# A change to a kernel

A Trainium2 kernel in Tile. Each change is traced through the code before it is run; then its result is given, and at the end why.

## The inputs

From the reference program:

~~~python
D_MODEL = 1024
BATCH = 1
SEQ = 256
DEPTH = 1
F32 = jnp.float32
MEM_LEN = 256
DIFF_HEADS = 8
DIFF_HEAD_DIM = 64
DIFF_V_DIM = 2 * DIFF_HEAD_DIM
ROPE_THETA = 500000.0
ROT_DIM = DIFF_HEAD_DIM // 4
Q_BLOCK = 128
GDN_HEADS = 8
GDN_HEAD_DIM = 128
CONV_WIDTH = 4
CHUNK = 64
MEM_HEADS = 4
MEM_HEAD_DIM = D_MODEL // MEM_HEADS
N_EXPERTS = 32
TOP_K = 4
EXPERT_FF = D_MODEL
SWIGLU_LIMIT = 7.0
SWIGLU_ALPHA = 1.702
EXPERT_BLOCK = 128
DEEPNORM_ALPHA = (2 * DEPTH) ** 0.25
DEEPNORM_BETA = (8 * DEPTH) ** -0.25
DIFF_QK_W = DIFF_HEADS * 2 * DIFF_HEAD_DIM
DIFF_V_W = DIFF_HEADS * DIFF_V_DIM
GDN_W = GDN_HEADS * GDN_HEAD_DIM
IN_SPLITS = (DIFF_QK_W, DIFF_QK_W, DIFF_V_W, GDN_W, GDN_W, GDN_W, GDN_W,
             GDN_HEADS, GDN_HEADS, D_MODEL, D_MODEL)
IN_PROJ_W = 3 * DIFF_QK_W + 4 * GDN_W + 2 * GDN_HEADS + 2 * D_MODEL
kernel_name = "hybrid_diffattn_gdn_moe_deepnorm"
~~~

The reference program's inputs, by name, type and shape:

~~~text
x: float32 [1, 256, 1024]
mem: float32 [1, 256, 1024]
positions: int32 [1, 256]
w_in: float32 [1, 1024, 9232]
diff_lambda_q1: float32 [1, 64]
diff_lambda_k1: float32 [1, 64]
diff_lambda_q2: float32 [1, 64]
diff_lambda_k2: float32 [1, 64]
diff_subln_g: float32 [1, 128]
w_diff_o: float32 [1, 1024, 1024]
gdn_conv_w: float32 [1, 4, 3072]
gdn_A_log: float32 [1, 8]
gdn_dt_bias: float32 [1, 8]
gdn_norm_g: float32 [1, 128]
w_gdn_o: float32 [1, 1024, 1024]
w_mix_o: float32 [1, 1024, 1024]
ln1_g: float32 [1, 1024]
ln1_b: float32 [1, 1024]
w_cq: float32 [1, 1024, 1024]
w_ck: float32 [1, 1024, 1024]
w_cv: float32 [1, 1024, 1024]
w_co: float32 [1, 1024, 1024]
ln2_g: float32 [1, 1024]
ln2_b: float32 [1, 1024]
w_router: float32 [1, 1024, 32]
b_router: float32 [1, 32]
w_exp_in: float32 [1, 32, 1024, 2048]
b_exp_in: float32 [1, 32, 2048]
w_exp_out: float32 [1, 32, 1024, 1024]
b_exp_out: float32 [1, 32, 1024]
ln3_g: float32 [1, 1024]
ln3_b: float32 [1, 1024]
~~~

## The kernel

This version passes the check below. Parts that the changes do not touch are left out, as marked.

~~~python
import math
from contextlib import ExitStack
import numpy as np
import concourse.bacc as bacc
import concourse.bass as bass
import concourse.tile as tile
from concourse import mybir
from concourse.bass_utils import run_bass_kernel_spmd
from concourse.masks import make_identity
from concourse._compat import with_exitstack
F32 = mybir.dt.float32
F32R = mybir.dt.float32r
BF16 = mybir.dt.bfloat16
I32 = mybir.dt.int32
U32 = mybir.dt.uint32
AF = mybir.ActivationFunctionType
OP = mybir.AluOpType
AX = mybir.AxisListType
P = 128
D = 1024
T = 256
NT = T // P
KT = D // P
E = 32
CAP = 64
HD = 8
NB = (2, 3, 3)
NRING = (3, 3, 3)
NG = 2
ND = 4
DP = 8
ALPHA = 2.0 ** 0.25
LAMBDA_INIT = 0.8 - 0.6 * math.exp(0.0)
NEG = -1.0e30
BIG = 3.0e38
ROPE_THETA = 500000.0
ROT = 16
DQ, DK, DV, GQ, GK, GV, GZ, GB, GA, GTA, GTB = (
    0, 1024, 2048, 3072, 4096, 5120, 6144, 7168, 7176, 7184, 8208)
@with_exitstack
def layer_kernel(ctx, tc, a, out, dbg=None):
    nc = tc.nc
    dbg = dbg or {}
    def probe(name, src):
        if name in dbg:
            nc.sync.dma_start(dbg[name], src)
    PSUM = bass.MemoryType.PSUM
    left, right = ExitStack(), ExitStack()
    def pool(stack, name, bufs=1, side="left"):
        return stack.enter_context(tc.tile_pool(name=name, bufs=bufs, side=side, reuse_waits="tile"))
    stP = ExitStack()
    pg = stP.enter_context(tc.tile_pool(name="pg", bufs=NB[0], space=PSUM))
    pj = stP.enter_context(tc.tile_pool(name="pj", bufs=NB[1], space=PSUM))
    pp = stP.enter_context(tc.tile_pool(name="pp", bufs=NB[2], space=PSUM))
    keep = pool(ctx, "keep")
    ring = pool(ctx, "ring", bufs=NRING[0])
    def gbank(name):
        return pg.tile([P, 512], F32, tag="pg", name=name)
    def jbank(name):
        return pj.tile([P, 512], F32, tag="pj", name=name)
    def bank(name):
        return pp.tile([P, 512], F32, tag="pp", name=name)
    def v4(ps):
        return ps.rearrange("p (u c) -> p u c", u=4)
    def v2(ps, n=2):
        return ps.rearrange("p (u c) -> p u c", u=2)
# ... lines 67 to 75 left out
    def wchunk(view, name, parts=1):
        w = ring.tile([P, 8, 512], F32, tag="ring", name=name)
        n = 512 // parts
        for c in range(0, 512, n):
            nc.sync.dma_start(w[:, :, c:c + n], view[:, :, c:c + n])
        return w
    def sq(name, half):
        return a[name][0].rearrange("(k p) n -> p k n", p=P)[:, :, half * 512:half * 512 + 512]
    def split_load(dst, src, name):
        h, l = dst
        raw = ring.tile([P, KT, T], F32, tag="ring", name=name + "raw")
        for q in range(2):
            ks = slice(4 * q, 4 * q + 4)
            nc.sync.dma_start(raw[:, ks], src[:, ks])
            if q == 0 and name == "xT":
                nc.sync.dma_start(feat, a["feat"])
        for q in range(2):
            ks = slice(4 * q, 4 * q + 4)
# ... lines 94 to 96 left out
    def hl_tile(p, tag, name):
        t = p.tile([P, 2, 8, T], F32R, tag=tag, name=name)
        return t[:, 0], t[:, 1]
    feat = wk.tile([P, 8 * 16 + 96 + 2], F32, name="feat")
# ... lines 101 to 103 left out
    rows = tp.tile([P, 16 + 256], F32, tag="u", name="rows")
    alog, dtb = rows[:, 0:8], rows[:, 8:16]
    lamv = rows[:, 16:272].rearrange("p (i d) -> p i d", i=4)
    posi = wk.tile([P, NT], I32, name="posi")
    xT = hl_tile(A0, "xT", "xT")
    xraw = split_load(xT, a["xT"], "xT")
    ws0 = [wchunk(w_in[0], "w_g00", 2)]
    nc.sync.dma_start(rows, a["rows"].to_broadcast([P, 16 + 256]))
    nc.sync.dma_start(posi, a["positions"].rearrange("o (t p) -> p (o t)", p=P))
    upper = wk.tile([P, P], F32, name="upper")
    nc.sync.dma_start(upper, a["masks"][:, 0:P])
    msk = mk.tile([P, 3 * P + 7 * 32], F32, name="msk")
    nc.sync.dma_start(msk, a["masks"][:, P:])
    ident = keep.tile([P, P], F32, name="ident")
    make_identity(nc, ident)
    iota_s = keep.tile([P, T], F32, name="iota_s")
    nc.gpsimd.iota(iota_s, pattern=[[1, T]], base=0, channel_multiplier=0,
                   allow_small_or_imprecise_dtypes=True)
    Gt = keep.tile([P, NT, E], F32, name="Gt")
    posm = keep.tile([P, NT, E], F32, name="posm")
    cnt_i = keep.tile([1, E], I32, name="cnt_i")
    ones = wk.tile([P, P], F32, name="ones")
    nc.gpsimd.memset(ones, 1.0)
    def rsqrt(p, v, n, tag, steps=3):
        h = p.tile([P, n], I32, tag=tag + "h", name=tag + "h")
        nc.vector.tensor_scalar(h, v.bitcast(I32), 1, None, op0=OP.arith_shift_right)
        s = p.tile([P, n], I32, tag=tag + "s", name=tag + "s")
        nc.vector.tensor_scalar(s, h, -1.0, float(0x5F3759DF), op0=OP.mult, op1=OP.add)
        y = s.bitcast(F32)
        t = p.tile([P, n], F32, tag=tag + "t", name=tag + "t")
        r = p.tile([P, n], F32, tag=tag + "r", name=tag + "r")
# ... lines 135 to 143 left out
    abT = tp.tile([16, T], F32, tag="th", name="abT")
# ... lines 145 to 148 left out
    ab = wk.tile([P, NT, 16], F32, name="ab")
    nc.vector.tensor_copy(ab, ps_ab2[:, 0:32].rearrange("p (t n) -> p t n", t=NT))
    nc.vector.tensor_scalar(convw, convw, 0.5, None, op0=OP.mult)
    def split(raw, shape, name):
        h = hl.tile(shape, F32R, tag="wh", name=name + "h")
        l = hl.tile(shape, F32R, tag="wl", name=name + "l")
        nc.scalar.activation(h, raw, AF.Copy)
        nc.vector.tensor_tensor(l, raw, h, op=OP.subtract)
        return h, l
    def proj_fm(ps, src, w, cb, name):
        h, l = split(w[:, :, cb * P:(cb + 1) * P], [P, KT, P], f"{name}{cb}")
        for k in range(KT):
            nc.tensor.matmul(ps, h[:, k, :], src[0][:, k, :], start=k == 0, stop=False)
            nc.tensor.matmul(ps, h[:, k, :], src[1][:, k, :], start=False, stop=False)
            nc.tensor.matmul(ps, l[:, k, :], src[0][:, k, :], start=False, stop=k == KT - 1)
# ... lines 164 to 177 left out
    def fm_chunk(src, view, name, half, done):
        w = wchunk(view, f"w_{name}{half}")
        def part(pr):
            ps = jbank(f"ps_{name}{half}{pr}")
            for j in range(2):
                proj_fm(ps[:, j * T:(j + 1) * T], src, w, pr * 2 + j, f"w{name}{half}")
            j0 = half * 4 + pr * 2
            done(slice(j0, j0 + 2), v2(ps))
        return [lambda: part(0), lambda: part(1)]
    def fm_pairs(src, view, name, done):
        for half in range(2):
            for part in fm_chunk(src, view(half), name, half, done):
                part()
    def gate_chunk(c):
        i, half = c // 2, c % 2
        return fm_chunk(xT, w_in[14 + c], f"gt{i}", half, lambda js, ps: nc.scalar.activation(
            gates[i][:, js, :], ps, AF.Tanh, scale=0.5))
    goT = hl_tile(A0, "goT", "goT")
    gates = [A0.tile([P, 8, T], F32, tag=f"gate{i}", name=f"gate{i}") for i in range(2)]
# ... lines 197 to 199 left out
    def split_evac(dst, hs, ts, ps, scale, name):
        h, l = dst[0][:, hs, ts], dst[1][:, hs, ts]
        nc.scalar.activation(h, ps, AF.Copy, scale=scale)
        nc.vector.scalar_tensor_tensor(l, ps, scale, h, op0=OP.mult, op1=OP.subtract)
    B32 = [slice(32 * b, 32 * b + 32) for b in range(4)]
    def cmask(i):
        return msk[:, None, 3 * P + 32 * i:3 * P + 32 * i + 32].to_broadcast([P, 4, 32])
    def c4(ps):
        return ps[:, 0:128].rearrange("p (u c) -> p u c", u=4)
    def turn(dst, src):
        nc.vector.transpose(dst.rearrange("p u c -> p (u c)"), src.rearrange("p u c -> p (u c)"))
    def diag(ps, l, r):
        for u in range(4):
            for b in range(4):
                nc.tensor.matmul(ps[B32[b], u * 32:u * 32 + 32], l[B32[b], u, :], r[B32[b], u, :],
                                 start=True, stop=True, tile_position=(32 * b, 32 * b))
    units = [(hl_, c) for hl_ in range(2) for c in range(2)]
    marks = []
    def gdn_proj(g, extra=()):
        res = []
        ws = [ws0.pop() if ws0 else wchunk(w_in[2 * g], f"w_g{g}0"), wchunk(w_in[2 * g + 1], f"w_g{g}1")]
        for i in range(3):
            dst = gp.tile([P, 2, T], F32, tag="qkv"[i] + "T", bufs=2, name=f"{'qkv'[i]}T{g}")
            u = tp.tile([P, 2, T], F32, tag="u", name=f"u{g}{i}")
# ... lines 224 to 235 left out
            th = tp.tile([P, 2, T], F32, tag="th", name=f"th{g}{i}")
# ... lines 237 to 241 left out
        zs = gp.tile([P, NT, 2 * P], F32, tag="zs", bufs=2, name=f"zs{g}")
# ... lines 243 to 248 left out
    def gdn_chain(g, QT, KTt, VT, zs):
        H = [2 * g, 2 * g + 1]
        Hs = slice(2 * g, 2 * g + 2)
        ps_n = gbank(f"ps_n{g}")
        for i, src in enumerate((QT, KTt)):
            s2 = tp.tile([P, 2, T], F32, tag="th", name=f"s2_{i}{g}")
# ... lines 255 to 260 left out
        ss = gp.tile([P, 2, NT, 2], F32, tag="ss", name=f"ss{g}")
# ... lines 262 to 265 left out
        bk = gp.tile([P, NT, 2], F32, tag="bk", name=f"bk{g}")
        nc.vector.tensor_tensor(bk, beta[:, :, Hs], rk, op=OP.mult)
        bk2 = gp.tile([P, NT, 2], F32, tag="bk2", name=f"bk2{g}")
        nc.vector.tensor_tensor(bk2, bk, rk, op=OP.mult)
        nbkg = gp.tile([P, 2], F32, tag="nbkg", name=f"nbkg{g}")
        nc.vector.scalar_tensor_tensor(nbkg, bk2[:, 1, :], -1.0, eG[:, 1, Hs], op0=OP.mult, op1=OP.mult)
        psT = gbank(f"psT{g}")
        for u, (hh, c) in enumerate(units):
            gcol = gdec[:, c, H[hh]:H[hh] + 1]
            sl = psT[:, u * P:(u + 1) * P]
            nc.tensor.matmul(sl, gcol.to_broadcast([P, P]), upper, start=True, stop=False)
            nc.tensor.matmul(sl, identb, m_decT, start=False, stop=True)
        qkT = gp.tile([P, 4, P], F32, tag="qkT", name=f"qkT{g}")
# ... lines 279 to 282 left out
        for u, (hh, c) in enumerate(units):
            gcol = gdec[:, c, H[hh]:H[hh] + 1]
            sl = psD[:, u * P:(u + 1) * P]
            nc.tensor.matmul(sl, gcol.to_broadcast([P, P]), upper, start=True, stop=False)
            nc.tensor.matmul(sl, identb, m_dec, start=False, stop=True)
        L = gp.tile([P, 4, P], F32, tag="L", name=f"L{g}")
# ... lines 289 to 298 left out
        Lc, Rc, Tc = (gp.tile([P, 4, 32], F32, tag=n, name=f"{n}{g}") for n in ("Lc", "Rc", "Tc"))
        for b in range(4):
            if b % 2:
                nc.vector.tensor_copy(Lc[B32[b]], L[B32[b], :, B32[b]])
            else:
                nc.scalar.activation(Lc[B32[b]], L[B32[b], :, B32[b]], AF.Copy)
        turn(Rc, Lc)
# ... lines 306 to 309 left out
        R = gp.tile([P, 4, P], F32, tag="R", name=f"R{g}")
# ... lines 311 to 314 left out
        kx = gp.tile([P, 4, P], F32, tag="kx", name=f"kx{g}")
        for u, (hh, c) in enumerate(units):
            s = eGl[:, 0, H[hh]:H[hh] + 1] if c == 0 else nbkg[:, hh:hh + 1]
            nc.scalar.activation(kx[:, u, :], ps_k[:, u * P:(u + 1) * P], AF.Copy, scale=s)
        ps_v = gbank(f"ps_v{g}")
        for u, (hh, c) in enumerate(units):
            nc.tensor.transpose(ps_v[:, u * P:(u + 1) * P], VT[:, hh, c * P:(c + 1) * P], ident)
        vb = gp.tile([P, 4, P], F32, tag="vb", name=f"vb{g}")
# ... lines 323 to 330 left out
        for n in range(4):
            p1 = gbank(f"p1_{g}_{n}")
            diag(p1, Lc, Rc)
            W = gp.tile([P, 4, 32], F32, tag="W", name=f"W{g}_{n}")
# ... lines 335 to 346 left out
        W = gp.tile([P, 4, 32], F32, tag="W", name=f"W{g}_4")
# ... lines 348 to 361 left out
        T6 = gp.tile([P, 4, 64], F32, tag="T6", name=f"T6{g}")[0:64]
# ... lines 363 to 365 left out
        W6 = gp.tile([P, 4, 64], F32, tag="W6", name=f"W6{g}")[0:64]
# ... lines 367 to 371 left out
        go = gp.tile([P, NT, 2, P], F32, tag="go", name=f"go{g}")
# ... lines 373 to 378 left out
        vw = gp.tile([P, 4, P], F32, tag="vw", name=f"vw{g}")
# ... lines 380 to 386 left out
        S = gp.tile([P, 2, P], F32, tag="T6", name=f"S{g}")
# ... lines 388 to 397 left out
        v1 = gp.tile([P, 2, P], F32, tag="W6", name=f"v1{g}")
# ... lines 399 to 407 left out
        gss = gp.tile([P, NT, 2], F32, tag="gss", name=f"gss{g}")
        for c in range(NT):
            for hh in range(2):
                j = tp.tile([P, P], F32, tag="same", bufs=1, name=f"gj{g}{c}{hh}")
                nc.scalar.activation(j, go[:, c, hh, :], AF.Square, accum_out=gss[:, c, hh:hh + 1])
        rq2 = gp.tile([P, NT, 2], F32, tag="rq2", name=f"rq2{g}")
# ... lines 414 to 417 left out
        gsc = gp.tile([P, NT, 2], F32, tag="gsc", name=f"gsc{g}")
# ... lines 419 to 428 left out
    def diff_v(g2):
        w = wchunk(w_in[12 + g2], f"w_dv{g2}")
        dv = dp.tile([P, NT, 512], F32, tag="dv", bufs=1, name=f"dv{g2}")
        pss = proj_tm(xT, w, 0, 512, f"dv{g2}")
        for t in range(NT):
            nc.scalar.activation(dv[:, t], pss[t], AF.Copy)
        return dv
    def diff_qk(g):
        w = wchunk(w_in[8 + g], f"w_d{g}")
        dT = dp.tile([P, 4, T], F32, tag="dT", bufs=1, name=f"dT{g}")
        pss = proj_tm(xT, w, 0, 512, f"d{g}")
        for t in range(NT):
            nm = f"d{g}{t}"
            tok = dp.tile([P, 512], F32, tag="tok", name="tok" + nm)
            nc.scalar.activation(tok, pss[t], AF.Copy)
            v = tok.rearrange("p (g d) -> p g d", d=64)
            t1, t2 = v[:, :, 0:8], v[:, :, 8:16]
            cb = cos[:, t, None, :].to_broadcast([P, 8, 8])
            sb = sin[:, t, None, :].to_broadcast([P, 8, 8])
            r4 = dp.tile([P, 4, 8, 8], F32, tag="r4", bufs=1, name="r4" + nm)
            nc.vector.tensor_tensor(r4[:, 0], t1, cb, op=OP.mult)
# ... lines 450 to 461 left out
    def diff_attn(g, dT, dv):
        do = dp.tile([P, NT, 2, P], F32, tag="do", bufs=1, name=f"do{g}")
        dss = dp.tile([P, NT, 2], F32, tag="dss", bufs=1, name=f"dss{g}")
        for hh in range(2):
            h = 2 * g + hh
            ex = dp.tile([P, 2, 2, T], F32, tag="ex", name=f"ex{h}")
            mx = dp.tile([P, 2, 2], F32, tag="mx", name=f"mx{h}")
            se = dp.tile([P, 2, 2], F32, tag="se", name=f"se{h}")
            for c in range(2):
                ps = bank(f"ps_s{h}{c}")
                rows = slice(c * 64, c * 64 + 64)
                q, k = dT[rows, hh], dT[rows, 2 + hh]
                nc.tensor.matmul(ps[:, 0:P], q[:, 0:P], k[:, 0:P], start=True, stop=False)
                nc.tensor.matmul(ps[:, 0:P], identb, m_causal, start=False, stop=True)
# ... lines 476 to 494 left out
            pT = dp.tile([P, 3, P], F32, tag="pT", name=f"pT{h}")
# ... lines 496 to 501 left out
            for t in range(NT):
                j = tp.tile([P, P], F32, tag="same", bufs=1, name=f"dj{h}{t}")
# ... lines 504 to 514 left out
    with tc.issue_after(marks[1].ins), tc.issue_after(marks[0].ins):
        beta = wk.tile([P, NT, HD], F32, name="beta")
        gdec = wk.tile([P, NT, HD], F32, name="gdec")
# ... lines 518 to 520 left out
        spx = wk.tile([P, NT, HD], F32, name="spx")
        spa = wk.tile([P, NT, HD], F32, name="spa")
        spu = wk.tile([P, NT, HD], F32, name="spu")
        nc.vector.tensor_tensor(spx, ab[:, :, 8:16], dtb[:, None, :].to_broadcast([P, NT, HD]), op=OP.add)
        nc.vector.tensor_scalar(spa, spx, -1.0, None, op0=OP.mult)
        nc.vector.tensor_tensor(spa, spa, spx, op=OP.min)
# ... lines 527 to 534 left out
        nc.vector.scalar_tensor_tensor(gdec, spx, 0.0, gdec, op0=OP.max, op1=OP.add)
        nc.vector.scalar_tensor_tensor(gdec, gdec, -1.0, alog[:, None, :].to_broadcast([P, NT, HD]),
                                       op0=OP.mult, op1=OP.mult)
        ps_c = gbank("ps_c")
# ... lines 539 to 541 left out
        Gc = wk.tile([P, NT, HD], F32, name="Gc")
        Gn = wk.tile([P, NT, HD], F32, name="Gn")
        eG = wk.tile([P, NT, HD], F32, name="eG")
        eGl = wk.tile([P, NT, HD], F32, name="eGl")
# ... lines 546 to 551 left out
        identb = wk.tile([P, P], BF16, name="identb")
        nc.scalar.activation(identb, ident, AF.Copy)
        addm = wk.tile([P, 3, P], BF16, name="addm")
# ... lines 555 to 557 left out
        lprod = tp.tile([P, 2, 64], F32, tag="th", name="lprod")
        nc.vector.tensor_tensor(lprod[:, 0, :], lamv[:, 0, :], lamv[:, 1, :], op=OP.mult)
        nc.vector.tensor_tensor(lprod[:, 1, :], lamv[:, 2, :], lamv[:, 3, :], op=OP.mult)
        lsum = wk.tile([P, 2], F32, name="lsum")
        nc.vector.tensor_reduce(lsum, lprod, axis=AX.X, op=OP.add)
        nc.scalar.activation(lsum, lsum, AF.Exp)
        nlam = wk.tile([P, 1], F32, name="nlam")
# ... lines 565 to 567 left out
        posf = wk.tile([P, NT], F32, name="posf")
        nc.vector.tensor_copy(posf, posi)
        invf = np.power(np.float32(ROPE_THETA), -np.arange(0, ROT, 2, dtype=np.float32) / np.float32(ROT))
        ang = wk.tile([P, NT, 8], F32, name="ang")
        for i in range(8):
            nc.vector.tensor_scalar(ang[:, :, i], posf, float(invf[i]), None, op0=OP.mult)
        rr = wk.tile([P, NT, 8], F32, name="rr")
        rn = wk.tile([P, NT, 8], F32, name="rn")
        MAGIC = 12582912.0
        TWO_PI = 2.0 * math.pi
# ... lines 578 to 588 left out
        PI_LO = 3.1415925
        nc.vector.tensor_scalar(rr, rr, PI_LO, -PI_LO, op0=OP.min, op1=OP.max)
        nc.vector.tensor_scalar(rn, rn, PI_LO, -PI_LO, op0=OP.min, op1=OP.max)
        sin = wk.tile([P, NT, 8], F32, name="sin")
        cos = wk.tile([P, NT, 8], F32, name="cos")
# ... lines 594 to 596 left out
    for g in range(4):
# ... lines 598 to 602 left out
        if g < 3:
            cur = gdn_proj(g + 1, gate_chunk(g) if g < NG else ())
    for c in range(NG, 4):
        for part in gate_chunk(c):
# ... lines 607 to 614 left out
    def load_ln(name, p, tag):
        gb = p.tile([P, 2, D], F32, tag=tag, bufs=1, name=name + "_gb")
        nc.gpsimd.dma_start(gb[:, 0], a[name + "_g"].to_broadcast([P, D]))
        nc.gpsimd.dma_start(gb[:, 1], a[name + "_b"].to_broadcast([P, D]))
        return gb
    memT = hl_tile(mp_, "memT", "memT")
    xt = mp_.tile([P, NT, D], F32, tag="xt", name="xt")
    nc.gpsimd.dma_start(xt, a["x"][0].rearrange("(t p) d -> p t d", p=P))
    wr = mp_.tile([P, KT, E], F32, name="wr")
    br = mp_.tile([P, E], F32, name="br")
    wrs = mp_.tile([P, 2, E], F32, name="wrs")
    wrb = mp_.tile([P, KT, E], F32, name="wrb")
    lsum = mp_.tile([P, E], F32, name="lsum_r")
    lshift = mp_.tile([P, E], F32, name="lshift")
    lgx = mp_.tile([P, NT, E + 4], F32, name="lgx")
    m8 = mp_.tile([P, NT, 8], F32, name="m8")
    Mk = mp_.tile([P, NT, E], F32, name="Mk")
    rest = mp_.tile([P, NT, E + 4], F32, name="rest")
    nm = mp_.tile([P, NT], F32, name="nm")
    s4 = mp_.tile([P, NT], F32, name="s4")
    mT = hl_tile(mq_, "mT", "mT")
    mkT = mq_.tile([P, 8, T], F32, name="mkT")
    ln1 = load_ln("ln1", mq_, "ln")
    def merge_a(js, ps):
        nc.vector.scalar_tensor_tensor(gates[0][:, js, :], gates[0][:, js, :], 1.0, ps, op0=OP.add, op1=OP.mult)
    def merge_b(js, ps):
        g0, g1 = gates[0][:, js, :], gates[1][:, js, :]
        nc.vector.scalar_tensor_tensor(g1, g1, 1.0, ps, op0=OP.add, op1=OP.mult)
        nc.vector.tensor_tensor(g0, g0, g1, op=OP.add)
        split_evac(mT, js, slice(0, T), g0, 0.5, "mT")
# ... lines 645 to 648 left out
    ring2 = pool(ctx, "ring2", bufs=NRING[1])
    x2 = late.tile([P, NT, D], F32, name="x2")
    acc = late.tile([P, NT, D], F32, name="acc")
    ln2T = late.tile([P, KT, 2], F32, name="ln2T")
    nc.gpsimd.dma_start(ln2T, a["ln2_T"])
    def moments(p, halves, tag):
        mv = p.tile([P, NT, 2], F32, tag="ln_mv", name=tag + "_mv")
        for t in range(NT):
            nc.vector.bn_aggr(mv[:, t], halves[:, t].rearrange("p a b -> p (a b)"))
        ve = p.tile([P, NT], F32, tag="ln_ve", name=tag + "_ve")
        nc.vector.tensor_scalar(ve, mv[:, :, 1], 1e-5, None, op0=OP.add)
        rs = rsqrt(p, ve, NT, "ln")
        nb = p.tile([P, NT], F32, tag="ln_nb", name=tag + "_nb")
        nc.vector.scalar_tensor_tensor(nb, mv[:, :, 0], -1.0, rs, op0=OP.mult, op1=OP.mult)
        return rs, nb
    def residual(src, wname, res, dst, done=None):
        st = wk.tile([P, NT, 2, 6], F32, tag="ln_st", name=wname + "st")
# ... lines 666 to 677 left out
    def turned(src, half, done):
        for t in range(NT):
            ps = bank(f"ps_turn{t}")
            for u in range(4):
                k = half * 4 + u
                nc.tensor.transpose(ps[:, u * P:(u + 1) * P], src[:, t, k * P:(k + 1) * P], ident)
            done(slice(half * 4, half * 4 + 4), slice(t * P, (t + 1) * P), v4(ps))
# ... lines 685 to 695 left out
    mv_ = mq_.tile([P, NT, D], F32, tag="ln", name="mv_")
# ... lines 697 to 704 left out
    b1 = late.tile([3 * E, 2 * D], BF16, name="b1")
    sel3 = late.tile([3 * E, E], BF16, name="sel3")
    braw = ring2.tile([3 * E, 2 * D], F32, tag="ring2", name="braw")
    for i in range(3):
        rows = slice(i * E, (i + 1) * E)
        nc.gpsimd.dma_start(braw[rows, :], a["b_exp_in"][0])
        nc.scalar.activation(sel3[rows, :], ident[rows, rows], AF.Copy)
    nc.scalar.activation(b1, braw, AF.Copy)
    for i in (1, 2):
        for j in range(i, 3):
            rows = slice(j * E, (j + 1) * E)
            nc.vector.tensor_tensor(braw[rows, :], braw[rows, :], b1[rows, :], op=OP.subtract)
            nc.scalar.activation(b1[rows, :], braw[rows, :], AF.Copy)
    nc.gpsimd.dma_start(wr, a["w_router"][0].rearrange("(k p) e -> p k e", p=P))
    nc.gpsimd.dma_start(br, a["b_router"].to_broadcast([P, E]))
    nc.vector.tensor_tensor(wrb, wr, ln2T[:, :, 1:2].to_broadcast([P, KT, E]), op=OP.mult)
    nc.vector.tensor_tensor(wr, wr, ln2T[:, :, 0:1].to_broadcast([P, KT, E]), op=OP.mult)
    nc.vector.tensor_reduce(wrs[:, 0], wr.rearrange("p k e -> p e k"), axis=AX.X, op=OP.add)
    nc.vector.tensor_reduce(wrs[:, 1], wrb.rearrange("p k e -> p e k"), axis=AX.X, op=OP.add)
# ... lines 724 to 728 left out
    cqT = mp_.tile([P, 8, T], F32, tag="xt", name="cqT")
    coT = hl_tile(mp_, "memT", "coT")
    def cross(h):
# ... lines 732 to 736 left out
        mx = tp.tile([P, 2], F32, tag="cmx", name=f"cmx{h}")
        se = tp.tile([P, 2], F32, tag="cse", name=f"cse{h}")
        ex = tp.tile([P, 2, T], F32, tag="u", name=f"cex{h}")
# ... lines 740 to 751 left out
        pT = tp.tile([P, 2, T], F32, tag="th", name=f"cpT{h}")
# ... lines 753 to 766 left out
    x2T = mp_.tile([P, 8, T], F32, tag="xt", name="x2T")
    ps_lg = [gbank(f"ps_lg{t}") for t in range(NT)]
    def router(half):
        turned(x2, half, lambda ks, ts, ps: nc.scalar.activation(x2T[:, ks, ts], ps, AF.Copy))
        for t in range(NT):
            for k in range(half * 4, half * 4 + 4):
                nc.tensor.matmul(ps_lg[t][:, 0:E], x2T[:, k, t * P:(t + 1) * P], wr[:, k, :], start=k == 0,
                                 stop=k == KT - 1)
# ... lines 775 to 803 left out
    nc.vector.reciprocal(s4, s4)
    nc.vector.tensor_tensor(Gt, Gt, s4[:, :, None].to_broadcast([P, NT, E]), op=OP.mult)
    nc.vector.tensor_copy(cnt_i, ps[0:1, 128:128 + E])
    probe("Gt", Gt)
# ... lines 808 to 811 left out
    pg = ctx.enter_context(tc.tile_pool(name="pg2", bufs=2, space=PSUM))
    pp = ctx.enter_context(tc.tile_pool(name="pp2", bufs=4, space=PSUM))
    px = ctx.enter_context(tc.tile_pool(name="px2", bufs=2, space=PSUM))
    stE = ExitStack()
    md = pool(stE, "md", bufs=2, side="right")
    ring3 = pool(ctx, "ring3")
    RINGS = [(ring2, "ring2")] * 3 + [(ring, "ring"), (ring3, "r0"), (ring3, "r1"), (ring, "ring"), (ring, "ring"),
                                      (ring3, "r2"), (ring3, "r3")]
    nslot, last = [0], [None]
    def slot(shape, name):
        p, tag = RINGS[nslot[0] % len(RINGS)]
        nslot[0] += 1
        return p.tile(shape, F32, tag=tag, name=name)
    def fetch(dst, view):
        with tc.issue_after(last[0].ins) if last[0] and nslot[0] <= len(RINGS) else ExitStack():
            last[0] = nc.sync.dma_start(dst, view)
    def echunk(shape, view, name, parts=1):
        w = slot(shape, name)
        r = shape[1] // parts
        for k in range(0, shape[1], r):
            fetch(w[:, k:k + r], view[:, k:k + r])
        return w
    w1v = a["w_exp_in"][0].rearrange("e (c k p) n -> e c p k n", k=2, p=P)
    w2v = a["w_exp_out"][0].rearrange("e (c k p) n -> e c p k n", k=4, p=P)
    def w1_views(e):
        return [([P, 2, 2 * D], w1v[e, c]) for c in range(4)]
    def w2_views(e):
        return [([P, 4, D], w2v[e, c]) for c in range(2)]
    BRANCH = (mybir.EngineType.PE, mybir.EngineType.DVE, mybir.EngineType.Activation)
    class Main:
        n, J, W = CAP, 2, 512
        def gate(self, name):
            return gbank(name)
        def bank(self, name):
            return bank(name)
        def tile(self, name):
            return md.tile([P, self.W], F32, tag="h", bufs=3, name=name)
    class Extra(Main):
        n, J, W = 32, 4, 256
        def gate(self, name):
            return px.tile([P, 512], F32, tag="px", name=name)
        bank = gate
        def tile(self, name):
            return md.tile([P, self.W], F32, tag="hx", bufs=3, name=name)
    main, extra = Main(), Extra()
    def gather(v, xg, oh, n, name):
        per = min(KT, 512 // n)
        for k0 in range(0, KT, per):
            ps = v.bank(name + f"p{k0}")
            for k in range(k0, k0 + per):
                for t in range(NT):
                    nc.tensor.matmul(ps[:, (k - k0) * n:(k - k0 + 1) * n], x2[:, t, k * P:(k + 1) * P],
                                     oh[:, t, :], start=t == 0, stop=t == NT - 1)
            for k in range(k0, k0 + per):
                sl = ps[:, (k - k0) * n:(k - k0 + 1) * n]
                if k % 2:
                    nc.vector.tensor_scalar(xg[:, k], sl, ln2T[:, k, 0:1], ln2T[:, k, 1:2], op0=OP.mult, op1=OP.add)
                else:
                    nc.scalar.activation(xg[:, k], sl, AF.Identity, scale=ln2T[:, k, 0:1], bias=ln2T[:, k, 1:2])
    def expert_in(v, e, xg, chunks, nm):
        n, W = v.n, v.W
        ps2 = v.gate("pgt" + nm), v.gate("pup" + nm)
        sel = sel3[:, e:e + 1].to_broadcast([3 * E, n])
        for i, ps in enumerate(ps2):
            for j in range(v.J):
                nc.tensor.matmul(ps[j * n:(j + 1) * n, :W], sel, b1[:, i * D + j * W:i * D + (j + 1) * W],
                                 start=True, stop=False)
        for c, w in enumerate(chunks):
            for i, ps in enumerate(ps2):
                for kk in range(2):
                    for j in range(v.J):
                        nc.tensor.matmul(ps[j * n:(j + 1) * n, :W], xg[:, 2 * c + kk, :],
                                         w[:, kk, i * D + j * W:i * D + (j + 1) * W],
                                         start=False, stop=c == 3 and kk == 1)
        return ps2
    def expert_act(v, ps2, at, nm):
        W = v.W
        pgt, pup = ps2[0][:, :W], ps2[1][:, :W]
        hg, th, hu = v.tile("hg" + nm), v.tile("th" + nm), v.tile("hu" + nm)
        nc.vector.tensor_scalar(hg, pgt, 7.0, None, op0=OP.min)
        nc.scalar.activation(th, hg, AF.Tanh, scale=0.851)
        nc.vector.scalar_tensor_tensor(hg, th, 1.0, hg, op0=OP.add, op1=OP.mult)
        nc.vector.tensor_scalar(hu, pup, 7.0, -7.0, op0=OP.min, op1=OP.max)
        nc.vector.scalar_tensor_tensor(hu, hu, 1.0, hg, op0=OP.add, op1=OP.mult)
        pt = v.bank("pt" + nm)
        for u in range(W // P):
            nc.tensor.transpose(pt[:, u * P:(u + 1) * P], hu[:, u * P:(u + 1) * P], ident)
        nc.scalar.activation(at, pt[:, :W], AF.Copy, scale=0.5)
    def expert_out(v, at, w2, swap, nm):
        n, J, W = v.n, v.J, v.W
        U = W // P
        at = at.rearrange("p (u c) -> p u c", c=P)
        py = v.bank("py" + nm)
        for c, w in enumerate(w2):
            for kk in range(4):
                k = 4 * c + kk
                for j in range(J):
                    hf = J - 1 - j if swap else j
                    nc.tensor.matmul(py[j * n:(j + 1) * n, :W], at[:, k % U, (k // U) * n:(k // U + 1) * n],
                                     w[:, kk, hf * W:(hf + 1) * W], start=k == 0, stop=k == KT - 1)
        return py[:, :W]
    def add_out(v, ct, y, rows, t, cols, nm):
        pc = v.bank(f"pc{t}" + nm)[:, :cols.stop - cols.start]
        nc.tensor.matmul(pc, ct[rows, t * P:(t + 1) * P], y[rows], start=True, stop=True)
        nc.vector.tensor_tensor(acc[:, t, cols], acc[:, t, cols], pc, op=OP.add)
    def gate_rows(v, og, ct, nm):
        ps = v.bank("pct" + nm)
        for t in range(NT):
            nc.tensor.transpose(ps[:, t * P:(t + 1) * P], og[:, t], ident)
        nc.vector.tensor_copy(ct, ps[:, :T])
    def extra_in(e, w1, base, at, ct, nm):
        n, J = extra.n, extra.J
        oh = md.tile([P, NT, n], F32, tag="ohx", bufs=1, name="oh" + nm)
        og = extra.tile("og" + nm)
        og4 = og.rearrange("p (t j n) -> p t j n", t=NT, j=J)
        xg = md.tile([P, KT, n], F32, tag="xgx", bufs=1, name="xg" + nm)
        nc.vector.tensor_tensor(oh, posm[:, :, e:e + 1].to_broadcast([P, NT, n]),
                                iota_s[:, None, base:base + n].to_broadcast([P, NT, n]), op=OP.is_equal)
        for t in range(NT):
            nc.vector.tensor_tensor(og4[:, t], oh[:, t, None, :].to_broadcast([P, J, n]),
                                    Gt[:, t, e:e + 1, None].to_broadcast([P, J, n]), op=OP.mult)
        gather(extra, xg, oh, n, "xg" + nm)
        gate_rows(extra, og.rearrange("p (t s) -> p t s", t=NT), ct, nm)
        ps2 = expert_in(extra, e, xg, w1, nm)
        expert_act(extra, ps2, at, nm)
    def extra_out(at, ct, w2, nm):
        extra_add(expert_out(extra, at, w2, False, nm), ct, nm)
    def extra_add(py, ct, nm):
        n, J, W = extra.n, extra.J, extra.W
        y = extra.tile("y" + nm)
        nc.scalar.activation(y, py, AF.Copy)
        for t in range(NT):
            for j in range(J):
                add_out(extra, ct, y, slice(j * n, (j + 1) * n), t, slice(j * W, (j + 1) * W), nm)
    def extra_tiles(nm):
        return (md.tile([P, 256], F32, tag="atx", bufs=1, name="at" + nm),
                md.tile([P, T], F32, tag="ctx", bufs=1, name="ct" + nm))
    def overflow_in(e, cnt, w1, w2):
        state = extra_tiles(f"x{e}")
        with tc.If(cnt > CAP):
            with tc.If(cnt > CAP + 32):
                for base in range(CAP + 32, T, 32):
                    nm = f"x{e}_{base}"
                    extra_in(e, w1, base, *state, nm)
                    extra_out(*state, w2, nm)
            extra_in(e, w1, CAP, *state, f"x{e}")
        return state
    def overflow_again(e):
        cnt = nc.values_load(cnt_i[0:1, e:e + 1], engines=BRANCH + (mybir.EngineType.Pool,))
        def again(nm, shape, view):
            w = ring3.tile(shape, F32, tag="r3", name="again" + nm)
            nc.gpsimd.dma_start(w, view)
            return w
        def block(base):
            nm = f"z{e}_{base}"
            state = extra_tiles(nm)
            extra_in(e, (again(nm, s, w) for s, w in w1_views(e)), base, *state, nm)
            py = expert_out(extra, state[0], (again(nm, s, w) for s, w in w2_views(e)), False, nm)
            extra_add(py, state[1], nm)
        with tc.If(cnt > CAP):
            block(CAP)
            with tc.If(cnt > CAP + 32):
                for base in range(CAP + 32, T, 32):
                    block(base)
    def overflow_out(e, cnt, state, w2):
        with tc.If(cnt > CAP):
            extra_out(*state, w2, f"x{e}")
    def prepare(pr):
        e = 2 * pr
        oh = md.tile([P, NT, 2, CAP], F32, tag="oh2", bufs=1, name=f"oh{pr}")
        og = md.tile([P, NT, 3, CAP], F32, tag="og2", bufs=1, name=f"og{pr}")
        for t in range(NT):
            nc.vector.tensor_tensor(oh[:, t], posm[:, t, e:e + 2, None].to_broadcast([P, 2, CAP]),
                                    iota_s[:, None, 0:CAP].to_broadcast([P, 2, CAP]), op=OP.is_equal)
        xg = md.tile([P, KT, 2 * CAP], F32, tag="xg", bufs=1, name=f"xg{pr}")
        gather(main, xg, oh.rearrange("p t n s -> p t (n s)"), 2 * CAP, f"xg{pr}")
        for t in range(NT):
            nc.vector.tensor_tensor(og[:, t, 0:2], oh[:, t], Gt[:, t, e:e + 2, None].to_broadcast([P, 2, CAP]),
                                    op=OP.mult)
            nc.vector.tensor_copy(og[:, t, 2], og[:, t, 0])
        return xg, og
    nxt = prepare(0)
    def acc_start():
        gb = slot([P, 3, D], "ln2_b2")
        fetch(gb[:, 0], a["ln2_g"].to_broadcast([P, D]))
        fetch(gb[:, 1], a["ln2_b"].to_broadcast([P, D]))
        ln2, b2 = gb[:, 0:2], gb[:E, 2]
        fetch(b2, a["b_exp_out"][0])
        ps = bank("ps_gT")
        for t in range(NT):
            nc.tensor.transpose(ps[:E, t * P:(t + 1) * P], Gt[:, t], ident)
        gT = main.tile("gT")[:E, :T]
        nc.scalar.activation(gT, ps[:E, :T], AF.Copy)
        for t in range(NT):
            nc.vector.scalar_tensor_tensor(acc[:, t], x2[:, t], ALPHA, ln2[:, 0], op0=OP.mult, op1=OP.mult)
            nc.vector.scalar_tensor_tensor(acc[:, t], ln2[:, 1], ALPHA, acc[:, t], op0=OP.mult, op1=OP.add)
            for half in range(2):
                hs = slice(half * 512, half * 512 + 512)
                ps = bank(f"ps_b2{t}{half}")
                nc.tensor.matmul(ps, gT[:, t * P:(t + 1) * P], b2[:, hs], start=True, stop=True)
                nc.vector.tensor_tensor(acc[:, t, hs], acc[:, t, hs], ps, op=OP.add)
    for pr in range(E // 2):
        xg, og = nxt
        Y = [md.tile([P, 512], F32, tag=f"Y{i}", bufs=1, name=f"Y{i}_{pr}") for i in range(2)]
        for i in range(2):
            e = 2 * pr + i
            w1 = [echunk(sh, view, f"w1_{e}_{c}") for c, (sh, view) in enumerate(w1_views(e))]
            w2 = [echunk(sh, view, f"w2_{e}_{c}", 4 if (e, c) == (E - 1, 1) else 1) for c, (sh, view) in enumerate(w2_views(e))]
            nm = f"{e}"
            cnt = nc.values_load(cnt_i[0:1, e:e + 1], engines=BRANCH)
            ps2 = expert_in(main, e, xg[:, :, i * CAP:(i + 1) * CAP], w1, nm)
            state = overflow_in(e, cnt, w1, w2) if e >= ND else None
            at = main.tile("at" + nm)
            expert_act(main, ps2, at, nm)
            py = expert_out(main, at, w2, i == 1, nm)
            for j in range(2):
                rows = slice(j * CAP, (j + 1) * CAP)
                if e == E - 1 and j == 0:
                    nc.vector.tensor_copy(Y[j ^ i][rows, :], py[rows, :])
                else:
                    nc.scalar.activation(Y[j ^ i][rows, :], py[rows, :], AF.Copy)
            if i == 1:
                cts = [md.tile([P, T], F32, tag=f"ct{j}", bufs=1, name=f"ct{j}_{pr}") for j in range(2)]
                for j in range(2):
                    gate_rows(main, og[:, :, j:j + 2].rearrange("p t a s -> p t (a s)"), cts[j], f"{pr}_{j}")
                if pr + 1 < E // 2:
                    nxt = prepare(pr + 1)
            if e == 0:
                acc_start()
            if e >= ND:
                overflow_out(e, cnt, state, w2)
        for t in range(NT):
            for half in range(2):
                add_out(main, cts[half], Y[half], slice(0, P), t, slice(half * 512, half * 512 + 512), f"{half}_{pr}")
        if pr == DP:
            for e in range(ND):
                overflow_again(e)
    ln3 = slot([P, 2, D], "ln3")
    nc.sync.dma_start(ln3[:, 0], a["ln3_g"].to_broadcast([P, D]))
    nc.sync.dma_start(ln3[:, 1], a["ln3_b"].to_broadcast([P, D]))
    st = md.tile([P, NT, 2, 6], F32, tag="ln_st", bufs=1, name="ln3st")
    for half in range(2):
        for t in range(NT):
            nc.vector.bn_stats(st[:, t, half], acc[:, t, half * 512:half * 512 + 512])
    rs, nb = moments(md, st, "ln3")
    for t in range(NT):
        for half in range(2):
            hs = slice(half * 512, half * 512 + 512)
            y = acc[:, t, hs]
            nc.scalar.activation(y, y, AF.Identity, scale=rs[:, t:t + 1], bias=nb[:, t:t + 1])
            nc.vector.tensor_tensor(y, y, ln3[:, 0, hs], op=OP.mult)
            nc.vector.tensor_tensor(y, y, ln3[:, 1, hs], op=OP.add)
            nc.sync.dma_start(out[0, t * P:(t + 1) * P, hs], y)
    stE.close()
def masks():
    p, f = np.arange(P)[:, None], np.arange(P)[None]
    q, c = p % 32, np.arange(32)[None]
    def level(s):
        return (q // (2 * s) == c // (2 * s)) & (q // s % 2 == 0) & (c // s % 2 == 1)
    low1 = (q // 2 == c // 2) & (q % 2 == 1) & (c % 2 == 0)
    parts = [f >= p, f < p, f >= p, f > p, q == c, -1 * level(1), -1 * low1] + [level(s) for s in (2, 4, 8, 16)]
    return np.ascontiguousarray(np.concatenate([np.asarray(m, np.float32) for m in parts], 1))
_PLAIN = ["x", "positions", "w_diff_o", "w_gdn_o", "w_mix_o", "ln1_g", "ln1_b", "w_cq", "w_ck", "w_cv", "w_co",
          "ln2_g", "ln2_b", "w_router", "b_router", "w_exp_in", "b_exp_in", "w_exp_out", "b_exp_out", "ln3_g",
          "ln3_b"]
def layout(inputs):
    arr = {n: np.ascontiguousarray(inputs[n]) for n in _PLAIN}
    fm = lambda v, n: np.ascontiguousarray(v.T.reshape(KT, P, n).transpose(1, 0, 2))
    arr["xT"] = fm(np.asarray(inputs["x"])[0], T)
    arr["memT"] = fm(np.asarray(inputs["mem"])[0], T)
    arr["ln2_T"] = fm(np.concatenate([inputs["ln2_g"], inputs["ln2_b"]]), 2)
    arr["masks"] = masks()
    cw = np.asarray(inputs["gdn_conv_w"])[0]
    w = np.asarray(inputs["w_in"])[0]
    c = lambda o, g: np.arange(o + 256 * g, o + 256 * g + 256)
    cols = []
    for g in range(4):
        cols += [c(GQ, g), c(GK, g), c(GV, g), c(GZ, g)]
    for g in range(4):
        cols += [c(DQ, g), c(DK, g)]
    cols += [np.arange(DV, DV + D), np.arange(GTA, GTA + 2 * D)]
    cols = np.concatenate(cols)
    arr["w_in"] = np.ascontiguousarray(w[:, cols].reshape(KT, P, 18, 512).transpose(2, 1, 0, 3))
    arr["feat"] = np.ascontiguousarray(np.concatenate([
        w[:, GB:GB + 16].reshape(KT, P, 16).transpose(1, 0, 2).reshape(P, 128),
        cw.reshape(4, 24, P).transpose(2, 1, 0).reshape(P, 96),
        np.asarray(inputs["gdn_norm_g"]).T, np.asarray(inputs["diff_subln_g"]).T], 1))
    arr["rows"] = np.ascontiguousarray(np.concatenate([np.asarray(inputs[n]) for n in (
        "gdn_A_log", "gdn_dt_bias", "diff_lambda_q1", "diff_lambda_k1", "diff_lambda_q2", "diff_lambda_k2")], 1))
    return arr
def build(arr, dbg_shapes=None):
    nc = bacc.Bacc("TRN2", target_bir_lowering=False, num_devices=1)
    a = {n: nc.dram_tensor(f"in_{n}_dram", v.shape, mybir.dt.from_np(v.dtype), kind="ExternalInput").ap()
         for n, v in arr.items()}
    out = nc.dram_tensor("out_0_dram", (1, T, D), F32, kind="ExternalOutput").ap()
    dbg = {n: nc.dram_tensor(f"dbg_{n}", s, F32, kind="ExternalOutput").ap()
           for n, s in (dbg_shapes or {}).items()}
    with tile.TileContext(nc) as tc:
        layer_kernel(tc, a, out, dbg)
    return nc
def kernel(**inputs):
    arr = layout(inputs)
    nc = build(arr)
    r = run_bass_kernel_spmd(nc, [{f"in_{n}_dram": v for n, v in arr.items()}], core_ids=[0])
    return r.results[0]["out_0_dram"]
~~~

## The check

Each version is built for the chip and then run in the instruction-level simulator with its race detector on. The run must end, and the outputs must be finite and agree with the reference within bounds. A version can fail by a data race, a semaphore race, a deadlock, NaN or inf, wrong values, a read of memory that it has not written, or a refusal by the build. The simulator fills memory that was never written with NaN and refuses most reads of bytes that still belong to an earlier tile. Tile gives a tile its slot at its first write; tiles of one tag take their slots in the order in which the code first writes them, while other ready work may be reordered; a deadlock over slots is found when the kernel is built. The race detector takes semaphore waits and drains, with what follows from them, as order. Queue order serves between TensorE's matmuls and transposes, except in the row-tile case below; on another engine it does not order a compute instruction's write after an earlier compute instruction's read, whatever the distance. It also counts as data races, when nothing orders them, two engines on one PSUM bank and 32-partition quadrant, reads included; two matmuls from different row tiles of one tiling mode into one bank and quadrant; and two Pool instructions in which different Q7 cores both read or both write the same 16 partitions, the cores being counted from each operand's start partition. A wait on an engine's compute instruction covers its earlier compute instructions. Most reads of SBUF or PSUM bytes last written under another tensor's name are refused, padding included.

## Change 1, to the kernel above

~~~diff
--- before.py
+++ after.py
@@ -1012,6 +1012,10 @@
                 nc.vector.tensor_tensor(acc[:, t, hs], acc[:, t, hs], ps, op=OP.add)
     for pr in range(E // 2):
         xg, og = nxt
+        if pr == E // 2 - 1:
+            ln3 = slot([P, 2, D], "ln3")
+            nc.sync.dma_start(ln3[:, 0], a["ln3_g"].to_broadcast([P, D]))
+            nc.sync.dma_start(ln3[:, 1], a["ln3_b"].to_broadcast([P, D]))
         Y = [md.tile([P, 512], F32, tag=f"Y{i}", bufs=1, name=f"Y{i}_{pr}") for i in range(2)]
         for i in range(2):
             e = 2 * pr + i
@@ -1026,14 +1030,12 @@
             py = expert_out(main, at, w2, i == 1, nm)
             for j in range(2):
                 rows = slice(j * CAP, (j + 1) * CAP)
-                if e == E - 1 and j == 0:
-                    nc.vector.tensor_copy(Y[j ^ i][rows, :], py[rows, :])
-                else:
-                    nc.scalar.activation(Y[j ^ i][rows, :], py[rows, :], AF.Copy)
-            if i == 1:
+                nc.scalar.activation(Y[j ^ i][rows, :], py[rows, :], AF.Copy)
+            if i == 0:
                 cts = [md.tile([P, T], F32, tag=f"ct{j}", bufs=1, name=f"ct{j}_{pr}") for j in range(2)]
                 for j in range(2):
                     gate_rows(main, og[:, :, j:j + 2].rearrange("p t a s -> p t (a s)"), cts[j], f"{pr}_{j}")
+            if i == 1:
                 if pr + 1 < E // 2:
                     nxt = prepare(pr + 1)
             if e == 0:
@@ -1046,9 +1048,6 @@
         if pr == DP:
             for e in range(ND):
                 overflow_again(e)
-    ln3 = slot([P, 2, D], "ln3")
-    nc.sync.dma_start(ln3[:, 0], a["ln3_g"].to_broadcast([P, D]))
-    nc.sync.dma_start(ln3[:, 1], a["ln3_b"].to_broadcast([P, D]))
     st = md.tile([P, NT, 2, 6], F32, tag="ln_st", bufs=1, name="ln3st")
     for half in range(2):
         for t in range(NT):
~~~

### Trace

1. The diff, hunk by hunk.
   - Hunk 1: at the top of the pair loop, when `pr == 15`, `ln3 = slot([P, 2, D], "ln3")` and two `nc.sync.dma_start` loads are issued. This touches `nslot`, the `RINGS` sequence and the slot tags.
   - Hunk 2a: the last expert's j = 0 evacuation of `py` moves from the Vector engine to the Scalar engine, with the same rows and target.
   - Hunk 2b: `cts` and `gate_rows` run at i == 0 instead of i == 1. This touches tags `ct0` and `ct1`, the `pp` PSUM pool and reads of `og`.
   - Hunk 3: the later ln3 allocation and loads are removed.

2. Slot numbering. `RINGS` has 10 entries: ring2 ×3, ring, r0, r1, ring, ring, r2, r3. Each expert takes 4 + 2 = 6 slots, and `acc_start`, run after expert 0, takes one. Experts 0 to 29 use 180 slots, plus 1, so `nslot` is 181 at the top of pr = 15.
   - Before: experts 30 and 31 took 181..192, and ln3 took 193, index 3, `ring`.
   - After: ln3 takes 181, index 1, `ring2`. Expert 30 takes 182..187 (indices 2..7) and expert 31 takes 188..193 (indices 8, 9, 0, 1, 2, 3).

   All slots are shaped for 16 KiB: `[P, 2, 2*D]` is 4096 fp32 and `[P, 4, D]` is 4096 fp32. ln3, at 8 KiB, fits in any of them.

3. Can ln3, held to the end of the kernel, be displaced or deadlock? ring2 has `NRING[1]` = 3 slots.
   - ring2 tiles in order at the end: 180 (index 0, expert 29's last w2), 181 ln3, 182 (w1_30_0), then 190, 191, 192 (indices 0, 1, 2: w1_31_2, w1_31_3, w2_31_0).
   - Five tiles first written after 180 rotate over three slots. With 180, ln3 and 182 occupying them, 190 takes 180's slot after expert 29 releases it.
   - 191 then needs a free slot: ln3 holds one until the final normalisation, 182 is freed when expert 30's first-layer matmuls and its overflow reads end, and 190 holds the third.

   If slots are taken from the free pool, 191 takes 182's slot. Then 192 needs 190's slot, w1_31_2, freed after expert 31's first layer and its overflow block.

4. Does that last wait close a cycle? Tile 192 is w2_31_0, written by a sync DMA through `fetch`. The readers of 190 are `expert_in(main, 31, ...)` and `overflow_in(31, ...)`. In `overflow_in`, `extra_in` reads w1, and the nested branch's `extra_out(*state, w2, nm)` reads w2:

   `with tc.If(cnt > CAP + 32): ... extra_in(e, w1, base, *state, nm); extra_out(*state, w2, nm)`, then `extra_in(e, w1, CAP, *state, f"x{e}")`.

   An `If` is scheduled as one discrete unit. This unit reads both w1 (all four chunks, 190 included) and w2 (192 included). So 190 cannot be released until the unit has finished, and the unit needs 192 to have been written. Tile 192 needs a slot of ring2, and 190 is one of the holders. The free-slot question is therefore decisive.

5. List the holders at the moment 192 asks. ring2's three slots hold ln3 (181), 190 (w1_31_2) and 191 (w1_31_3).
   - ln3 is last read by `nc.vector.tensor_tensor(y, y, ln3[:, 1, hs], op=OP.add)` at the very end, which depends on `acc`, hence on expert 31's `py`.
   - 190 and 191 are read by the expert 31 overflow unit, which needs 192.
   - Expert 31's output needs 192 as well.

   No holder can be released before 192 is written, so 192 never gets a slot. A rotation by order instead of a free pool gives the same jam: the requests 180, 181, 182, 190, 191, 192 exceed three slots, and 190, 191, 192 plus ln3 must all be live at once, which makes four in three slots.

6. Was the same true before? Old pr 15: expert 30 on 181..186 (indices 1..6), expert 31 on 187..192 (indices 7, 8, 9, 0, 1, 2), ln3 on 193 (index 3).
   - ring2's last three were 190, 191, 192, all of expert 31, with nothing else live, which fits three slots.
   - ring2 needed 180, 181, 182 released by experts 29 and 30 only.

   In an ordinary pair, an expert's six consecutive slots hold at most three ring2 tiles, so the unit's simultaneous need is met. The long-lived ln3 is the extra holder.

7. Do the other pools matter? In the new numbering, expert 31 uses 188 (r2), 189 (r3), 190, 191, 192 (ring2) and 193 (index 3, `ring`). `ring` has three slots and its earlier tiles belong to expert 30, so they are released. The jam lies in ring2 alone. Does `issue_after` alter it? `nslot[0] <= len(RINGS)` is false this late, so it adds no edge.

8. Can 192 take its slot ahead of ln3? Tiles of a tag are first written in code order: ln3 is written at 181, before 182, 190, 191, 192. Its loads have no dependency but a free slot, so it is placed first. Could the scheduler free ln3 and reload it? Nothing in the code does so; its release depends on all its accessors.

9. The moved `gate_rows`. At i == 0, `og` comes from `nxt`, prepared at the previous pair's i == 1, or before the loop for pr 0, so all of `og[:, t, 0:3]` is written. `ct0` and `ct1` have bufs=1; the previous pair's `add_out` reads of `cts` precede in code, so the new writes wait for them. `og2` stays live until these transposes, now earlier, before `prepare(pr + 1)`. `gate_rows` uses a `pp` bank ("pct") written in order and freed by its copy. For pr 0, `acc_start` follows independently.

10. The Scalar evacuation of `py[rows, :]` at e = 31 matches the form used for every other expert: fp32 PSUM to SBUF on the same rows, and Y rows covered by j ^ i = 1 then 0. The PSUM bank is read by one engine, so no two engines' reads meet on a bank and quadrant.

11. Weighing. Hunks 2a and 2b close. Hunks 1 and 3 put a tile with a kernel-long life into the second of the ring2 positions, and expert 31's w1 chunks 2 and 3 and w2 chunk 0 are all in ring2 too, needed together by the overflow unit of `e >= ND`. Four live tiles on three slots form a cycle on every schedule that keeps the tag's order. The forecast is a deadlock over slots, found when the kernel is built.

Verdict before the run: it deadlocks (chance of passing: 4 in 100).

### Result

The version deadlocked.

~~~text
DeadlockException: Deadlock detected!
Tile w2_31_0_43802 (needed by I-43803, InstDMACopy from kernel.py::827) is waiting for a slot of tag 'ring2' of pool 'ring2' (bufs=3); all of that tag's slots are held by ln3_42605, w1_31_2_43798, w1_31_3_43800.
If the tiles on a line above must be live at the same time, raise bufs= for their tag or give some of them another tag.
  line 1113, in kernel: nc = build(arr)
  line 1108, in build: with tile.TileContext(nc) as tc:
~~~

## Trying a fix

Step 5 found it: w2_31_0 waits on ring2's three slots, held by ln3, w1_31_2 and w1_31_3. ln3 needs a place outside ring2 that leaves nslot alone; tag "ring" serves, since experts 30 and 31 never need more than two of its three slots at once.

~~~diff
--- before.py
+++ after.py
@@ -1014,5 +1014,5 @@
         xg, og = nxt
         if pr == E // 2 - 1:
-            ln3 = slot([P, 2, D], "ln3")
+            ln3 = ring.tile([P, 2, D], F32, tag="ring", name="ln3")
             nc.sync.dma_start(ln3[:, 0], a["ln3_g"].to_broadcast([P, D]))
             nc.sync.dma_start(ln3[:, 1], a["ln3_b"].to_broadcast([P, D]))
~~~

Expert 30 returns to 181..186 and expert 31 to 187..192, so ring2 holds only 190, 191 and 192 at the end. On ring, ln3 lives beside 183 and 186, exactly three; 187 then takes a slot that expert 30 releases. No space is added. The risk is a fault in the earlier gate_rows or another order of PSUM banks that the deadlock hid; their inputs and slots look sound. Chance of passing: 90 in 100.

The patched version passed the check.

The run confirms that `ln3` outside `ring2` clears the deadlock, and that the moved `gate_rows` and Scalar evacuation pass with it; it proves no hunk alone, and was not on a chip. The patch cures the fault for the check. It has a price in order: `w1_31_0` now needs a `ring` slot that expert 30 frees, where expert 29's served before. Raising `bufs` of `ring2` is another place, if space allows.

## Why change 1 failed

The message gives one half of the rule: a tile waits while every slot of its tag is held. The other half is how Tile frees a slot: only after its tile's last use. Before the change `ln3` drew the last number of the rotation, so no expert's chunk had to follow it in its tag, and the three `ring2` chunks of the last expert had the tag to themselves.

On a chip. The build stops while the instructions are being ordered, so no program exists and nothing reaches a chip.

The trace in hindsight. The forecast was right. Steps 2 to 5 decided it, and they hold: the recount gives the very holders and the waiting tile that the message prints. The message does not say why the two w1 chunks were held; the `tc.If` reading in steps 4 and 5 explains it, but no run isolates it. The patched version keeps the changes of steps 9 and 10, the earlier `gate_rows` and the Scalar evacuation, and passes with them.

To carry over. When an allocation moves within a shared slot rotation, recount which tag it and every later tile now draw. Then check that the long-lived tile and all tiles of its tag that must be live with it fit that tag's `bufs`; a conditional block needs at once every tile that it reads and that is written before it, outside the block.
